# A third paired row in the down projection's fast product, and a later schedule for the output projection's first block

A Trainium2 kernel in Tile, reviewed for correctness before it was run.

## The reference

~~~python
import jax, jax.numpy as jnp
from jax import lax
import numpy as np
D_MODEL = 2048
BATCH = 1
SEQ = 256
DEPTH = 1
MEM_LEN = 256
CONV_DIM = D_MODEL // 2
CONV_KERNEL = 31
SCONV_DIM = D_MODEL // 2
SCONV_KERNEL = 3
XATTN_DIM = D_MODEL // 2
XATTN_HEADS = 4
XATTN_HEAD_DIM = XATTN_DIM // XATTN_HEADS
N_BRANCH = 3
D_FF = 4 * D_MODEL
EPS = 1e-6
IN_SIZES = (CONV_DIM, CONV_DIM, SCONV_DIM, SCONV_DIM, SCONV_DIM, XATTN_DIM, N_BRANCH * D_MODEL)
IN_DIM = int(sum(IN_SIZES))
IN_SPLITS = tuple(int(v) for v in np.cumsum(IN_SIZES)[:-1])
kernel_name = "hybrid_conformer_shortconv_memxattn_block"
def rms_norm(x, g):
    xf = x.astype(jnp.float32)
    y = xf * lax.rsqrt(jnp.mean(xf * xf, axis=-1, keepdims=True) + EPS)
    return (y * g.astype(jnp.float32)).astype(x.dtype)
def layer_norm(x, g, b):
    xf = x.astype(jnp.float32)
    mu = jnp.mean(xf, axis=-1, keepdims=True)
    var = jnp.mean(jnp.square(xf - mu), axis=-1, keepdims=True)
    y = (xf - mu) * lax.rsqrt(var + EPS)
    return (y * g.astype(jnp.float32) + b.astype(jnp.float32)).astype(x.dtype)
def causal_depthwise_conv(u, w):
    k, c = w.shape
    return lax.conv_general_dilated(
        u, w[:, None, :].astype(u.dtype),
        window_strides=(1,), padding=[(k - 1, 0)],
        dimension_numbers=("NWC", "WIO", "NWC"),
        feature_group_count=c)
def memory_cross_attention(q, mem_n, w_kv):
    b, s, _ = q.shape
    m = mem_n.shape[1]
    kv = mem_n @ w_kv
    k, v = jnp.split(kv, 2, axis=-1)
    qh = q.reshape(b, s, XATTN_HEADS, XATTN_HEAD_DIM)
    kh = k.reshape(b, m, XATTN_HEADS, XATTN_HEAD_DIM)
    vh = v.reshape(b, m, XATTN_HEADS, XATTN_HEAD_DIM)
    scale = XATTN_HEAD_DIM ** -0.5
    scores = jnp.einsum("bshd,bmhd->bhsm", qh, kh).astype(jnp.float32) * scale
    probs = jax.nn.softmax(scores, axis=-1).astype(v.dtype)
    o = jnp.einsum("bhsm,bmhd->bshd", probs, vh)
    return o.reshape(b, s, XATTN_DIM)
def hybrid_layer(x, mem, g_mix_pre, w_in, conv_a_w, conv_a_b, ln_a_g, ln_a_b, w_a_out,
                 conv_b_w, w_b_out, g_mem, w_kv, w_x_out, w_o, g_mix_post,
                 g_mlp_pre, w_up, w_down, g_mlp_post):
    b, s, d = x.shape
    h = rms_norm(x, g_mix_pre)
    proj = h @ w_in
    a_val, a_gate, sb, sc, sx, q, gates = jnp.split(proj, IN_SPLITS, axis=-1)
    a = a_val * jax.nn.sigmoid(a_gate)
    a = causal_depthwise_conv(a, conv_a_w) + conv_a_b
    a = jax.nn.silu(layer_norm(a, ln_a_g, ln_a_b))
    y_a = a @ w_a_out
    u = causal_depthwise_conv(sc * sx, conv_b_w)
    y_b = (sb * u) @ w_b_out
    mem_n = rms_norm(mem, g_mem)
    y_x = memory_cross_attention(q, mem_n, w_kv) @ w_x_out
    g = jax.nn.sigmoid(gates).reshape(b, s, N_BRANCH, d)
    merged = g[:, :, 0] * y_a + g[:, :, 1] * y_b + g[:, :, 2] * y_x
    x = x + rms_norm(merged @ w_o, g_mix_post)
    h = rms_norm(x, g_mlp_pre)
    f = jnp.square(jax.nn.relu(h @ w_up)) @ w_down
    x = x + rms_norm(f, g_mlp_post)
    return x
def setup_inputs(seed: int = 0) -> dict:
    key = jax.random.key(seed)
    ks = jax.random.split(key, 24)
    f32 = jnp.float32
    def nrm(k, shape, scale):
        return jax.random.normal(k, shape, f32) * scale
    def gain(k, shape):
        return 1.0 + 0.02 * jax.random.normal(k, shape, f32)
    L, D = DEPTH, D_MODEL
    return {
        "x": nrm(ks[0], (BATCH, SEQ, D), 1.0),
        "mem": nrm(ks[1], (BATCH, MEM_LEN, D), 1.0),
        "g_mix_pre": gain(ks[2], (L, D)),
        "w_in": nrm(ks[3], (L, D, IN_DIM), D ** -0.5),
        "conv_a_w": nrm(ks[4], (L, CONV_KERNEL, CONV_DIM), CONV_KERNEL ** -0.5),
        "conv_a_b": nrm(ks[5], (L, CONV_DIM), 0.02),
        "ln_a_g": gain(ks[6], (L, CONV_DIM)),
        "ln_a_b": nrm(ks[7], (L, CONV_DIM), 0.02),
        "w_a_out": nrm(ks[8], (L, CONV_DIM, D), CONV_DIM ** -0.5),
        "conv_b_w": nrm(ks[9], (L, SCONV_KERNEL, SCONV_DIM), SCONV_KERNEL ** -0.5),
        "w_b_out": nrm(ks[10], (L, SCONV_DIM, D), SCONV_DIM ** -0.5),
        "g_mem": gain(ks[11], (L, D)),
        "w_kv": nrm(ks[12], (L, D, 2 * XATTN_DIM), D ** -0.5),
        "w_x_out": nrm(ks[13], (L, XATTN_DIM, D), XATTN_DIM ** -0.5),
        "w_o": nrm(ks[14], (L, D, D), D ** -0.5),
        "g_mix_post": gain(ks[15], (L, D)),
        "g_mlp_pre": gain(ks[16], (L, D)),
        "w_up": nrm(ks[17], (L, D, D_FF), D ** -0.5),
        "w_down": nrm(ks[18], (L, D_FF, D), D_FF ** -0.5),
        "g_mlp_post": gain(ks[19], (L, D)),
    }
def reference(x, mem, g_mix_pre, w_in, conv_a_w, conv_a_b, ln_a_g, ln_a_b, w_a_out,
              conv_b_w, w_b_out, g_mem, w_kv, w_x_out, w_o, g_mix_post,
              g_mlp_pre, w_up, w_down, g_mlp_post):
    for l in range(DEPTH):
        x = hybrid_layer(x, mem, g_mix_pre[l], w_in[l], conv_a_w[l], conv_a_b[l],
                         ln_a_g[l], ln_a_b[l], w_a_out[l], conv_b_w[l], w_b_out[l],
                         g_mem[l], w_kv[l], w_x_out[l], w_o[l], g_mix_post[l],
                         g_mlp_pre[l], w_up[l], w_down[l], g_mlp_post[l])
    return x
_drawn_inputs = setup_inputs
def setup_inputs(seed=0):
    import zlib
    import numpy as np
    out = dict(_drawn_inputs(seed))
    spreads = {}
    factors = {'conv_a_b': 3.23,
     'ln_a_g': 28.102,
     'ln_a_b': 30.125,
     'g_mem': 8.0,
     'g_mix_post': 3.691,
     'g_mlp_pre': 13.712,
     'g_mlp_post': 18.513}
    for name, (base, spread) in spreads.items():
        noise = np.random.default_rng([zlib.crc32(name.encode()), seed]).standard_normal(out[name].shape)
        drawn = base * np.exp(spread * noise) if base else spread * noise
        out[name] = __import__('jax').numpy.asarray(drawn.astype(out[name].dtype))
    for name, factor in factors.items():
        out[name] = (out[name] * factor).astype(out[name].dtype)
    return out
~~~

## The kernel before

This version passed the check below.

~~~python
from contextlib import ExitStack
import concourse.bass as bass
import concourse.tile as tile
from concourse import mybir
from concourse.masks import make_identity
from concourse._compat import with_exitstack
F32 = mybir.dt.float32
F32R = mybir.dt.float32r
BF16 = mybir.dt.bfloat16
AF = mybir.ActivationFunctionType
ALU = mybir.AluOpType
AX = mybir.AxisListType
P = 128
D = 2048
T = 256
KD = D // P
CH = 1024
NH = 4
HD = 256
FF = 8192
EPS = 1e-6
KA = 31
KB = 3
NC5 = 512
QS = HD ** -0.5
C_AV, C_AG, C_SB, C_SC, C_SX, C_Q, C_G = 0, 1024, 2048, 3072, 4096, 5120, 6144
V_MIX, V_MEM, V_MLP = 0, 16, 32
V_CAB, V_LNG, V_LNB = 48, 56, 64
V_CBW = 72
V_CAW = 96
V_N = 96 + KA * 8
TAPS = 3
X_PAIRS = ((0, 8), (1, 9), (2, 10))
GATES = ((0, 3), (2, 3), (0, 3))
O_PAIRS = ((0, 4), (1, 5), (2, 6))
D_PAIRS = ((0, 4), (1, 5))
TQ = ((0, 0), (1, 0), (0, 1), (1, 1))
LOOK = 4
PRIO = 400
RAW = 6
@with_exitstack
def tile_hybrid_block(ctx, tc, x, head, xT, mem, memT, vecs, w_in, w_a_out, w_b_out, w_kv, w_x_out, w_o,
                      g_mix_post, w_up, w_down, g_mlp_post, out):
    nc = tc.nc
    const = ctx.enter_context(tc.tile_pool(name="const", bufs=1))
    wp = ctx.enter_context(tc.tile_pool(name="wp", bufs=2))
    big = ctx.enter_context(tc.tile_pool(name="big", bufs=13))
    sm = ctx.enter_context(tc.tile_pool(name="sm", bufs=2))
    dram = ctx.enter_context(tc.tile_pool(name="dram", bufs=1, space=bass.MemoryType.DRAM))
    ps = ctx.enter_context(tc.tile_pool(name="ps", bufs=8, space=bass.MemoryType.PSUM))
    uid = [0]
    def name(p):
        uid[0] += 1
        return f"{p}_{uid[0]}"
    def bank():
        return ps.tile([P, 512], F32, tag="bank", name=name("bank"))
    def t8(shape, dt=F32):
        return big.tile(shape, dt, tag="t8", name=name("t8"))
    def t1k(cols=T, bufs=6):
        return sm.tile([P, cols], F32, tag=f"t{cols}", name=name("s"), bufs=bufs)
    def tiny(cols, bufs=12):
        return sm.tile([P, cols], F32, tag=f"tiny{cols}", name=name("y"), bufs=bufs)
    def mm(o, a, b, start, stop):
        nc.tensor.matmul(o, a, b, start=start, stop=stop)
    units = []
    ready = []
    pace = [None]
    def plan(w, row0, col0, nk=KD, sizes=None, gain=None):
        k = 0
        got = []
        for s in sizes or [2] * (nk // 2):
            units.append((w, row0 + k * P, col0, s, None if gain is None else gain + k))
            got.append((len(units) - 1, k, s))
            k += s
        return got
    def plan_rows(w, row0, col0, nk, pairs=(), lead=2, hold=0):
        taken = [k for p in pairs for k in p]
        rows = [("row", k, None) for k in range(nk) if k not in taken]
        parts = [(4 * j + at, what, k, j) for j, (k0, k1) in enumerate(pairs)
                 for what, k, at in (("first", k0, 0), ("second", k1, 1), ("outer", k0, 4.5), ("inner", k0, 6.5))]
        parts = [p[1:] for p in sorted(parts)]
        order, among = rows[:lead], rows[lead:-1]
        for n, p in enumerate(parts):
            while n >= hold and among and (len(among) - 0.5) * (len(parts) - hold) >= (len(rows) - 1 - lead) * (len(parts) - n):
                order.append(among.pop(0))
            order.append(p)
        got = []
        for what, k, j in order + among + rows[-1:]:
            units.append((w, row0 + k * P, col0, (what, j), None))
            got.append((what, k, j, len(units) - 1))
        return got, pairs
    held = {}
    def row_tiles():
        return (wp.tile([P, 2, NC5], F32R, tag="wh", name=name("wh"), bufs=5),
                wp.tile([P, 2, NC5], F32R, tag="wl", name=name("wl"), bufs=5))
    def fetch_row(w, r0, c0, what, j):
        part = slice(0, 2)
        if what == "inner":
            raw = held.pop(("first", j))
            del held["second", j]
        else:
            raw = wp.tile([P, 2, NC5], F32, tag="raw", name=name("raw"), bufs=RAW)
        if what == "outer":
            a, b = held["first", j], held["second", j]
            nc.vector.tensor_tensor(raw[:, 0], a[:, 1], b[:, 0], ALU.add)
            nc.vector.tensor_tensor(raw[:, 1], raw[:, 0], b[:, 1], ALU.add)
        elif what != "inner":
            nc.sync.dma_start(raw, w[r0:r0 + P, c0:c0 + 2 * NC5].rearrange("p (c n) -> p c n", c=2))
            held[what, j] = raw
            if what == "first":
                part = slice(1, 2)
        h, l = row_tiles()
        nc.scalar.copy(h[:, part], raw[:, part])
        pace[0] = nc.vector.tensor_tensor(l[:, part], raw[:, part], h[:, part].bitcast(F32), ALU.subtract).ins
        if what == "first":
            nc.gpsimd.dma_start(raw[:, 1], raw[:, 0], accum_op=ALU.add)
        elif what == "second":
            nc.gpsimd.dma_start(held["first", j][:, 0], raw[:, 0], accum_op=ALU.add)
        ready.append([(h[:, q], l[:, q]) for q in range(2)])
    def fetch_next():
        w, r0, c0, s, gain = units[len(ready)]
        if isinstance(s, tuple):
            return fetch_row(w, r0, c0, *s)
        raw = wp.tile([P, s, NC5], F32, tag="raw", name=name("raw"), bufs=RAW)
        nc.sync.dma_start(raw, w[r0:r0 + s * P, c0:c0 + NC5].rearrange("(k p) n -> p k n", p=P))
        h = wp.tile([P, s, NC5], F32R, tag="wh", name=name("wh"), bufs=5)
        l = wp.tile([P, s, NC5], F32R, tag="wl", name=name("wl"), bufs=5)
        if gain is None:
            nc.scalar.copy(h, raw)
            pace[0] = nc.vector.tensor_tensor(l, raw, h.bitcast(F32), ALU.subtract).ins
        else:
            for j in range(s):
                g = vec[:, gain + j:gain + j + 1]
                nc.scalar.mul(h[:, j, :], raw[:, j, :], g)
                pace[0] = nc.vector.scalar_tensor_tensor(l[:, j, :], raw[:, j, :], g, h[:, j, :].bitcast(F32),
                                                         ALU.mult, ALU.subtract).ins
        parts = [(h[:, j, :], l[:, j, :]) for j in range(s)]
        ready.append(parts)
    def fetch(upto):
        with tc.high_priority(offset=PRIO):
            while len(ready) <= min(upto, len(units) - 1):
                fetch_next()
    taps = []
    steps = []
    def between(ntaps=TAPS):
        if steps:
            steps.pop(0)()
        with tc.issue_after(pace[0]):
            for _ in range(min(ntaps, len(taps))):
                taps.pop(0)()
    def soon():
        return tc.high_priority(offset=2 * PRIO)
    def drain():
        while steps:
            steps.pop(0)()
    def in_unit(u):
        fetch(u + LOOK)
        return ready[u]
    def mm_channels(acc, k0, nk, parts, act, low_first, ts=None):
        lo = 0 if ts is None else ts.start
        both = [b.rearrange("p (h t) -> p h t", h=2) for b in acc]
        both = both if ts is None else [b[:, :, ts] for b in both]
        acts = [act(k0 + j) if ts is None else act(k0 + j)[:, :, ts] for j in range(len(parts))]
        def high():
            for j, (wh, wl) in enumerate(parts):
                for c in range(4):
                    mm(both[c], wh[:, c * P:(c + 1) * P], acts[j], k0 + j == 0 and lo == 0, k0 + j == nk - 1)
        def low():
            for j, (wh, wl) in enumerate(parts):
                for c in range(4):
                    mm(both[c][:, 0], wl[:, c * P:(c + 1) * P], acts[j][:, 0], False, False)
        for part in (low, high) if low_first else (high, low):
            part()
    def channels_first(group, act, nk=KD, late=None):
        acc = [bank() for _ in range(4)]
        turn = {u: (len(group) - n) % 2 == 1 for n, (u, k0, s) in enumerate(group)}
        turn[group[0][0]] = False
        lists = [group]
        if late is not None:
            lag = len(late) // 2
            lists = [group[lag:]]
            for t in range(2):
                for u, k0, s in group[:lag]:
                    w = in_unit(u)
                    mm_channels(acc, k0, nk, w, act, turn[u], slice(t * P, (t + 1) * P))
                    late.pop(0)()
        for u, k0, s in lists[0]:
            w = in_unit(u)
            mm_channels(acc, k0, nk, w, act, turn[u])
            if (k0 + s) % 4 == 0:
                between()
        return acc
    def mm_tokens(b, t, k, nk, wh, wl, a, cs=slice(0, NC5)):
        ts = slice(t * P, (t + 1) * P)
        b = b[:, :cs.stop - cs.start]
        mm(b, a[:, 0, ts], wh[:, cs], k == 0, False)
        mm(b, a[:, 0, ts], wl[:, cs], False, False)
        mm(b, a[:, 1, ts], wh[:, cs], False, k == nk - 1)
    def tokens_first(group, act, nk=KD, late=None, fine=False):
        acc = [bank() for _ in range(3 if fine else 2)]
        parts = [[(acc[0], slice(0, NC5))], [(acc[1], slice(0, NC5))]]
        if fine:
            parts[1] = [(acc[1], slice(0, T)), (acc[2], slice(T, NC5))]
        def do(group, t, parts):
            for u, k0, s in group:
                w = in_unit(u)
                for j in range(s):
                    for b, cs in parts:
                        mm_tokens(b, t, k0 + j, nk, *w[j], act(k0 + j), cs)
        for unit in group if late is None else group[:-4]:
            u, k0, s = unit
            w = in_unit(u)
            for j in range(s):
                for t in range(2):
                    for b, cs in parts[t]:
                        mm_tokens(b, t, k0 + j, nk, *w[j], act(k0 + j), cs)
            if (k0 + s) % 4 == 0:
                between()
        if late is not None:
            for t in range(2):
                do(group[-4:-2], t, parts[t])
                late.pop(0)(acc)
                for part in parts[t]:
                    do(group[-2:], t, [part])
                    late.pop(0)(acc)
        return acc
    def block(rows, act, forms=None, gathered=None):
        todo = []
        rows, pairs = rows
        def tile_of(k, t):
            return lambda: [act(k)[:, i, t * P:(t + 1) * P] for i in range(2)]
        def form(j, i):
            return lambda: [f[:, j, i, :] for f in forms]
        for what, k, j, u in rows:
            if what == "row":
                todo += [(u, f"C{t + 1}{2 - q}", tile_of(k, t), q) for t, q in TQ]
            elif what == "first":
                todo.append((u, "P1", tile_of(k, 0), 1))
            elif what == "second":
                todo += [(u, "C11", tile_of(k, 0), 1), (u, "C12", form(j, 3), 0)]
            elif what == "outer":
                todo += [(u, "P6", form(j, 1), 0), (u, "C21", tile_of(pairs[j][1], 1), 1)]
            else:
                todo += [(u, "Q5", form(j, 0), 1), (u, "P7", form(j, 2), 0)]
        todo[:8] = sorted(todo[:8], key=lambda x: x[1])
        last = {x[1]: i for i, x in enumerate(todo)}
        end = max((i for c, i in last.items() if c[0] != "C"), default=None)
        acc = {}
        for i, (u, c, a, q) in enumerate(todo):
            wh, wl = in_unit(u)[q]
            ah, al = a()
            first = c not in acc
            if first:
                acc[c] = bank()
            mm(acc[c], ah, wh, first, False)
            mm(acc[c], ah, wl, False, False)
            mm(acc[c], al, wh, False, i == last[c])
            if i == end:
                with soon():
                    gathered(acc)
            if i % 8 == 7:
                between()
        return acc
    def t512():
        return sm.tile([P, NC5], F32, tag="u512", name=name("u"), bufs=3)
    def gather(acc, sums):
        p1, u2 = sums(0, 1), t512()
        nc.scalar.copy(p1, acc["P1"])
        nc.vector.tensor_tensor(u2, acc["P6"], p1, ALU.add)
        nc.vector.tensor_tensor(sums(1, 1), acc["P7"], u2, ALU.add)
        nc.vector.tensor_tensor(sums(0, 0), acc["Q5"], u2, ALU.subtract)
        nc.vector.tensor_tensor(sums(1, 0), acc["Q5"], sums(1, 1), ALU.subtract)
    def gather_add(acc, sums):
        p1, u3 = t512(), t512()
        nc.scalar.copy(p1, acc["P1"])
        nc.vector.tensor_tensor(sums(0, 1), acc["P1"], sums(0, 1), ALU.add)
        nc.vector.tensor_tensor(p1, acc["P6"], p1, ALU.add)
        nc.vector.tensor_tensor(u3, acc["P7"], p1, ALU.add)
        nc.vector.tensor_tensor(p1, acc["Q5"], p1, ALU.subtract)
        nc.vector.tensor_tensor(sums(1, 1), sums(1, 1), u3, ALU.add)
        nc.vector.tensor_tensor(u3, acc["Q5"], u3, ALU.subtract)
        nc.vector.tensor_tensor(sums(0, 0), sums(0, 0), p1, ALU.add)
        nc.vector.tensor_tensor(sums(1, 0), sums(1, 0), u3, ALU.add)
    def halves(b, dst):
        t = t1k()
        nc.scalar.copy(t, b[:, T:])
        nc.vector.tensor_tensor(dst, b[:, :T], t, ALU.add)
    def split(src, dst_h, dst_l):
        nc.scalar.copy(dst_h, src)
        nc.vector.tensor_tensor(dst_l, src, dst_h.bitcast(F32), ALU.subtract)
    def pair(tiles):
        return lambda k: tiles[k // 4][:, k % 4]
    g_gate, g_y, g_up, g_dn = {}, {}, {}, {}
    g_q = [plan(w_in, 0, C_Q + i * NC5, sizes=[1, 1] + [2] * 7 if i == 0 else None) for i in range(2)]
    g_k, g_v, g_ag, g_av = [None] * 2, [None] * 2, [None] * 2, [None] * 2
    def plan_conformer(i):
        g_ag[i] = plan(w_in, 0, C_AG + i * NC5)
        g_av[i] = plan(w_in, 0, C_AV + i * NC5)
    plan_conformer(0)
    plan_conformer(1)
    for i in range(2):
        g_k[i] = plan(w_kv, 0, i * NC5)
        g_v[i] = plan(w_kv, 0, CH + i * NC5)
    def lagged(b, w):
        for n in range(2):
            g_gate[b, n] = plan_rows(w_in, 0, C_G + b * D + n * 2 * NC5, KD, X_PAIRS[:GATES[b][n]])
            g_y[b, n] = plan_rows(w, 0, n * 2 * NC5, 8)
    g_sc, g_sx, g_sb = [], [], []
    lagged(2, w_x_out)
    for i in range(2):
        g_sc.append(plan(w_in, 0, C_SC + i * NC5))
        g_sx.append(plan(w_in, 0, C_SX + i * NC5))
        g_sb.append(plan(w_in, 0, C_SB + i * NC5))
    lagged(1, w_b_out)
    lagged(0, w_a_out)
    g_o = [plan_rows(w_o, 0, 0, KD, O_PAIRS, hold=5), None] + [plan(w_o, 0, n * NC5) for n in (2, 3)]
    for blk in range(4):
        for g in range(4):
            g_up[blk, g] = plan(w_up, 0, blk * D + g * NC5, gain=V_MLP)
        for n in range(2):
            if blk < 3 or n == 0:
                g_dn[blk, n] = plan_rows(w_down, blk * D, n * 2 * NC5, KD, D_PAIRS, lead=4)
    for n in (2, 3):
        g_dn[3, n] = plan(w_down, 3 * D, n * NC5)
    vec = const.tile([P, V_N], F32, name="vec")
    ones = const.tile([P, P], F32, name="ones")
    nc.vector.memset(ones, 1.0)
    warm = const.tile([P, 1], F32, name="warm")
    nc.scalar.activation(warm, ones[:, 0:1], AF.Square)
    raws = {}
    def load_T(src, goff, tiles, k0, n):
        if src is head:
            both = t8([P, 1 + T])
            nc.sync.dma_start(both, head)
            raw = both[:, 1:].rearrange("p (k t) -> p k t", k=1)
        else:
            raw = t8([P, n, T])
            nc.sync.dma_start(raw, src[k0 * P:(k0 + n) * P, :].rearrange("(k p) t -> p k t", p=P))
        raws.setdefault(goff, []).append(raw)
        if k0 % 4 == 0:
            tiles.append(t8([P, 4, 2, T], F32R))
        for j in range(n):
            k = k0 + j
            g = both[:, 0:1] if src is head else vec[:, goff + k:goff + k + 1]
            hl = tiles[k // 4][:, k % 4]
            nc.scalar.mul(hl[:, 0, :], raw[:, j, :], g)
            nc.vector.scalar_tensor_tensor(hl[:, 1, :], raw[:, j, :], g, hl[:, 0, :].bitcast(F32),
                                           ALU.mult, ALU.subtract)
    xt, mt = [], []
    load_T(head, V_MIX, xt, 0, 1)
    fetch_next()
    nc.sync.dma_start(vec[:, :V_CAB], vecs[:, :V_CAB])
    fetch_next()
    for k0, n, nf in ((1, 3, 1), (4, 4, 2), (8, 4, 2), (12, 4, 2)):
        load_T(xT, V_MIX, xt, k0, n)
        for _ in range(nf):
            fetch_next()
    xg, mg = pair(xt), pair(mt)
    nc.sync.dma_start(vec[:, V_CAB:], vecs[:, V_CAB:])
    ident = const.tile([P, P], F32, name="ident")
    make_identity(nc, ident)
    mhalf = const.tile([P, 2], F32, name="mhalf")
    nc.gpsimd.memset(mhalf, -0.5)
    mean = [None]
    def rsqrt_mean(ssq, n, cols=2):
        v = tiny(cols)
        mean[0] = nc.vector.tensor_scalar(v, ssq, 1.0 / n, EPS, ALU.mult, ALU.add).ins
        r = tiny(cols)
        nc.gpsimd.tensor_tensor(r, v, mhalf[:, :cols], ALU.pow)
        return r
    def over_partitions(r, dst):
        b = bank()
        for t in range(2):
            dg = t1k(P, bufs=2)
            nc.vector.tensor_scalar(dg, ident, r[:, t:t + 1], None, ALU.mult)
            mm(b[:, t * P:(t + 1) * P], ones, dg, t == 0, t == 1)
        nc.vector.tensor_copy(dst, b[:, :T])
    def square_sum(goff, j, acc):
        raw = raws[goff][j]
        nc.scalar.activation(raw, raw, AF.Square)
        d = t1k() if j else acc
        nc.vector.tensor_reduce(d, raw.rearrange("p k t -> p t k"), AX.X, ALU.add)
        if j:
            nc.vector.tensor_tensor(acc, acc, d, ALU.add)
    def token_rsqrt(acc, n):
        b = bank()
        for t in range(2):
            mm(b[:, t:t + 1], acc[:, t * P:(t + 1) * P], ones[:, 0:1], t == 0, t == 1)
        return rsqrt_mean(b[:, 0:2], n)
    qt, kt, vt, oT, r_of = [None] * 2, [None] * 2, [None] * 2, [None] * 2, {}
    rx_bc = const.tile([P, T], F32, name="rx_bc")
    rm_bc = const.tile([P, T], F32, name="rm_bc")
    qsc = const.tile([P, 2], F32, name="qsc")
    nqsc = const.tile([P, 2], F32, name="nqsc")
    def queries(i, banks):
        qt[i] = t8([P, 4, 2, T], F32R)
        for c, b in enumerate(banks):
            s = t1k()
            halves(b, s)
            split(s, qt[i][:, c, 0, :], qt[i][:, c, 1, :])
    def keys(i, banks):
        kt[i] = t8([P, 4, 2, T], F32R)
        for c, b in enumerate(banks):
            s = t1k()
            halves(b, s)
            s2 = t1k()
            nc.vector.tensor_tensor(s2, s, rm_bc, ALU.mult)
            split(s2, kt[i][:, c, 0, :], kt[i][:, c, 1, :])
    def values(i, banks):
        vt[i] = v = t8([P, 2, 2, NC5], F32R)
        rm = r_of["m"]
        for m_, b in enumerate(banks):
            nc.scalar.mul(v[:, m_, 0, :], b, rm[:, m_:m_ + 1])
            nc.vector.scalar_tensor_tensor(v[:, m_, 1, :], b, rm[:, m_:m_ + 1], v[:, m_, 0, :].bitcast(F32),
                                           ALU.mult, ALU.subtract)
    def stats_x():
        r_of["x"] = rx = token_rsqrt(rx_bc, D)
        nc.vector.tensor_scalar(qsc, rx, QS, None, ALU.mult)
        nc.vector.tensor_scalar(nqsc, rx, -QS, None, ALU.mult)
    def stats_m():
        r_of["m"] = token_rsqrt(rm_bc, D)
    def attention(i, hd):
        st = {}
        def scores():
            sc = bank()
            for t in range(2):
                ts = slice(t * P, (t + 1) * P)
                o = sc[:, t * T:(t + 1) * T]
                for c in range(2):
                    q, kk = qt[i][:, 2 * hd + c], kt[i][:, 2 * hd + c]
                    mm(o, q[:, 0, ts], kk[:, 0], t == 0 and c == 0, False)
                    mm(o, q[:, 0, ts], kk[:, 1], False, False)
                    mm(o, q[:, 1, ts], kk[:, 0], False, t == 1 and c == 1)
            mx = tiny(2)
            nc.vector.tensor_reduce(mx, sc.rearrange("p (t m) -> p t m", t=2), AX.X, ALU.max)
            nb = tiny(2)
            nc.vector.tensor_tensor(nb, mx, nqsc, ALU.mult)
            st["pr"] = pr = t1k(2 * T, bufs=2)
            z = tiny(2)
            for t in range(2):
                nc.scalar.activation(pr[:, t * T:(t + 1) * T], sc[:, t * T:(t + 1) * T], AF.Exp,
                                     bias=nb[:, t:t + 1], scale=qsc[:, t:t + 1], accum_out=z[:, t:t + 1])
            rz = tiny(2)
            nc.vector.reciprocal(rz, z)
            for t in range(2):
                nc.vector.tensor_scalar(pr[:, t * T:(t + 1) * T], pr[:, t * T:(t + 1) * T], rz[:, t:t + 1], None,
                                        ALU.mult)
        def turn():
            pT = bank()
            for t in range(2):
                for m_ in range(2):
                    nc.tensor.transpose(pT[:, m_ * T + t * P:m_ * T + (t + 1) * P],
                                        st["pr"][:, t * T + m_ * P:t * T + (m_ + 1) * P], ident)
            st["pt"] = pt = sm.tile([P, 2, 2, T], F32R, tag="pt", name=name("pt"), bufs=1)
            split(pT.rearrange("p (m t) -> p m t", m=2), pt[:, :, 0, :], pt[:, :, 1, :])
        def mix():
            pt, v = st["pt"], vt[i]
            if hd == 0:
                oT[i] = t8([P, 4, 2, T], F32R)
            banks = []
            for c in range(2):
                b = bank()
                cs = slice((2 * hd + c) * P, (2 * hd + c + 1) * P)
                mm(b, v[:, 0, 0, cs], pt[:, 0], True, False)
                mm(b[:, :T], v[:, 0, 1, cs], pt[:, 0, 0], False, False)
                mm(b[:, :T], v[:, 1, 1, cs], pt[:, 1, 0], False, False)
                mm(b, v[:, 1, 0, cs], pt[:, 1], False, True)
                banks.append(b)
            for c, b in enumerate(banks):
                s = t1k()
                halves(b, s)
                split(s, oT[i][:, 2 * hd + c, 0, :], oT[i][:, 2 * hd + c, 1, :])
        return scores, turn, mix
    a_pad = big.tile([P, 8, KA - 1 + T], F32, tag="apad", name="a_pad", bufs=1)
    nc.gpsimd.memset(a_pad[:, :, 0:KA - 1], 0.0)
    conv = t8([P, 8, T])
    def tap(c, k):
        w = vec[:, V_CAW + k * 8 + c:V_CAW + k * 8 + c + 1]
        src = a_pad[:, c, k:k + T]
        if k == 0:
            nc.vector.tensor_scalar(conv[:, c, :], src, w, vec[:, V_CAB + c:V_CAB + c + 1], ALU.mult, ALU.add)
        else:
            nc.vector.scalar_tensor_tensor(conv[:, c, :], src, w, conv[:, c, :], ALU.mult, ALU.add)
    def conformer_in(i):
        sg = t8([P, 4, T])
        for c, b in enumerate(channels_first(g_ag[i], xg)):
            s = t1k()
            halves(b, s)
            nc.vector.tensor_tensor(s, s, rx_bc, ALU.mult)
            nc.scalar.activation(s, s, AF.Sigmoid)
            nc.vector.tensor_tensor(sg[:, c, :], s, rx_bc, ALU.mult)
        for c, b in enumerate(channels_first(g_av[i], xg)):
            s = t1k()
            halves(b, s)
            nc.vector.tensor_tensor(a_pad[:, i * 4 + c, KA - 1:], s, sg[:, c, :], ALU.mult)
        taps.extend(lambda c=c, k=k: tap(c, k) for k in range(KA) for c in range(4 * i, 4 * i + 4))
    def mem_part(k):
        load_T(memT, V_MEM, mt, 4 * k, 4)
    def sq_x(*parts):
        for j in parts:
            square_sum(V_MIX, j, rx_bc)
    def sq_m(j):
        square_sum(V_MEM, j, rm_bc)
    queries(0, channels_first(g_q[0], xg))
    steps += [lambda: sq_x(0, 1), lambda: sq_x(2, 3), lambda: sq_x(4), stats_x, lambda: over_partitions(r_of["x"], rx_bc),
              lambda: mem_part(0), lambda: mem_part(1), lambda: mem_part(2), lambda: mem_part(3),
              lambda: sq_m(0), lambda: sq_m(1), lambda: sq_m(2), lambda: sq_m(3), stats_m,
              lambda: over_partitions(r_of["m"], rm_bc)]
    queries(1, channels_first(g_q[1], xg))
    conformer_in(0)
    conformer_in(1)
    drain()
    keys(0, channels_first(g_k[0], mg))
    values(0, tokens_first(g_v[0], mg))
    a0, a1 = attention(0, 0), attention(0, 1)
    steps += [lambda: None, a0[0], a1[0], a0[1], a0[2], a1[1], a1[2]]
    keys(1, channels_first(g_k[1], mg))
    values(1, tokens_first(g_v[1], mg))
    drain()
    a0, a1 = attention(1, 0), attention(1, 1)
    steps += [lambda: None, a0[0], a1[0], a0[1], a0[2], a1[1], a1[2]]
    m = [None, None]
    def quarter_sums(tiles, pairs, into):
        n = len(pairs)
        f = t8([P, n, 4, P])
        both = t8([P, 2, n, T])
        for i in range(2):
            k = pairs[0][i]
            hl = tiles[k // 4][:, k % 4:k % 4 + n]
            nc.vector.tensor_tensor(both[:, i], hl[:, :, 0, :].bitcast(F32), hl[:, :, 1, :].bitcast(F32), ALU.add)
        a11, a21, a12, a22 = (both[:, i, :, t * P:(t + 1) * P] for i in range(2) for t in range(2))
        nc.vector.tensor_tensor(f[:, :, 0, :], a21, a22, ALU.subtract)
        nc.vector.tensor_tensor(f[:, :, 1, :], f[:, :, 0, :], a11, ALU.subtract)
        nc.vector.tensor_tensor(f[:, :, 2, :], a11, a21, ALU.subtract)
        nc.vector.tensor_tensor(f[:, :, 3, :], a12, f[:, :, 1, :], ALU.add)
        fh, fl = t8([P, n, 4, P], F32R), t8([P, n, 4, P], F32R)
        split(f, fh, fl)
        into.extend([fh, fl])
    xf, of = [], []
    def gates(b, n):
        s = t8([P, 2, 2, NC5])
        acc = block(g_gate[b, n], xg, xf, lambda acc: gather(acc, lambda t, q: s[:, t, q, :]))
        with soon():
            for t, q in TQ:
                src = acc[f"C{t + 1}{2 - q}"]
                if GATES[b][n]:
                    nc.vector.tensor_tensor(s[:, t, q, :], src, s[:, t, q, :], ALU.add)
                    src = s[:, t, q, :]
                nc.scalar.activation(s[:, t, q, :], src, AF.Sigmoid, scale=r_of["x"][:, t:t + 1])
        return s
    def out_of(b, n, act, s):
        acc = block(g_y[b, n], act)
        if b == 2:
            m[n] = t8([P, 2, 2, NC5])
        for t, q in TQ:
            y, mn, sn = acc[f"C{t + 1}{2 - q}"], m[n][:, q, t, :], s[:, t, q, :]
            if b == 2:
                nc.vector.tensor_tensor(mn, y, sn, ALU.mult)
            else:
                nc.vector.tensor_tensor(sn, y, sn, ALU.mult)
                nc.vector.tensor_tensor(mn, mn, sn, ALU.add)
    def branch(b, act, behind=lambda n: None, amid=lambda n: None):
        for n in range(2):
            s = gates(b, n)
            if n == 0:
                drain()
            amid(n)
            out_of(b, n, act, s)
            behind(2 * n)
            behind(2 * n + 1)
    steps.append(lambda: quarter_sums(xt, X_PAIRS, xf))
    branch(2, pair(oT))
    uT = [None, None]
    for i in range(2):
        cx = t8([P, 4, KB - 1 + T])
        nc.gpsimd.memset(cx[:, :, 0:KB - 1], 0.0)
        for c, b in enumerate(channels_first(g_sc[i], xg)):
            s = t1k()
            halves(b, s)
            nc.vector.tensor_tensor(cx[:, c, KB - 1:], s, rx_bc, ALU.mult)
        for c, b in enumerate(channels_first(g_sx[i], xg)):
            s = t1k()
            halves(b, s)
            nc.vector.tensor_tensor(s, s, rx_bc, ALU.mult)
            nc.vector.tensor_tensor(cx[:, c, KB - 1:], cx[:, c, KB - 1:], s, ALU.mult)
        u = t8([P, 4, T])
        for c in range(4):
            for k in range(KB):
                w = vec[:, V_CBW + k * 8 + i * 4 + c:V_CBW + k * 8 + i * 4 + c + 1]
                if k == 0:
                    nc.vector.tensor_scalar(u[:, c, :], cx[:, c, 0:T], w, None, ALU.mult)
                else:
                    nc.vector.scalar_tensor_tensor(u[:, c, :], cx[:, c, k:k + T], w, u[:, c, :], ALU.mult, ALU.add)
            nc.vector.tensor_tensor(u[:, c, :], u[:, c, :], rx_bc, ALU.mult)
        banks = channels_first(g_sb[i], xg)
        uT[i] = t8([P, 4, 2, T], F32R)
        for c, b in enumerate(banks):
            s = t1k()
            halves(b, s)
            nc.vector.tensor_tensor(s, s, u[:, c, :], ALU.mult)
            split(s, uT[i][:, c, 0, :], uT[i][:, c, 1, :])
    aT = [None, None]
    ln = {}
    def every_channel(v):
        return v.rearrange("p (o t) -> p o t", o=1).broadcast_to([P, 8, T])
    def channel_sum(src):
        ln["s"] = s = t1k()
        nc.vector.tensor_reduce(s, src.rearrange("p c t -> p t c"), AX.X, ALU.add)
    def ln_mean():
        b = bank()
        mm(b[:, :T], ones, ln["s"], True, True)
        mu = t1k()
        nc.vector.tensor_scalar(mu, b[:, :T], 1.0 / CH, None, ALU.mult)
        nc.vector.tensor_tensor(conv, conv, every_channel(mu), ALU.subtract)
    def ln_square():
        sq = t8([P, 8, T])
        nc.scalar.activation(sq, conv, AF.Square)
        channel_sum(sq)
    def ln_var():
        ln["r"] = token_rsqrt(ln["s"], CH)
    def ln_scale():
        bc = t1k()
        over_partitions(ln["r"], bc)
        nc.vector.tensor_tensor(conv, conv, every_channel(bc), ALU.mult)
    def swish():
        sg = t8([P, 8, T])
        for c in range(8):
            g, bb = vec[:, V_LNG + c:V_LNG + c + 1], vec[:, V_LNB + c:V_LNB + c + 1]
            nc.scalar.activation(sg[:, c, :], conv[:, c, :], AF.Sigmoid, bias=bb, scale=g)
            nc.vector.tensor_scalar(conv[:, c, :], conv[:, c, :], g, bb, ALU.mult, ALU.add)
        nc.vector.tensor_tensor(conv, conv, sg, ALU.mult)
    def ln_out(i):
        aT[i] = t8([P, 4, 2, T], F32R)
        split(conv[:, i * 4:(i + 1) * 4, :], aT[i][:, :, 0, :], aT[i][:, :, 1, :])
    branch(1, pair(uT))
    while taps:
        taps.pop(0)()
    steps += [lambda: channel_sum(conv), ln_mean, ln_square, ln_var, ln_scale, swish, lambda: ln_out(0),
              lambda: ln_out(1)]
    merged = [None] * 4
    def turn_merged(n):
        mtile = t8([P, 4, 2, T], F32R)
        for j in range(2):
            b = bank()
            bv = b.rearrange("p (k t) -> p k t", k=2)
            for k in range(2):
                for t in range(2):
                    nc.tensor.transpose(bv[:, k, t * P:(t + 1) * P],
                                        m[n // 2][:, n % 2, t, (2 * j + k) * P:(2 * j + k + 1) * P], ident)
            split(bv, mtile[:, 2 * j:2 * j + 2, 0, :], mtile[:, 2 * j:2 * j + 2, 1, :])
        merged[n] = mtile
    def sums_for_o(n):
        if n == 1:
            steps.append(lambda: quarter_sums(merged, O_PAIRS, of))
    branch(0, lambda k: pair(aT)(k), behind=lambda n: steps.append(lambda: turn_merged(n)), amid=sums_for_o)
    xr, x2 = [], []
    gp = a_pad.rearrange("p c t -> p (c t)")[:, :D]
    nc.sync.dma_start(gp, g_mix_post.partition_broadcast(P))
    for t in range(2):
        xr.append(t8([P, D]))
        nc.sync.dma_start(xr[t], x[t * P:(t + 1) * P, :])
        x2.append(t8([P, D]))
    sso = [const.tile([P, 4], F32, name=f"sso{t}") for t in range(2)]
    ss2 = [const.tile([P, 4], F32, name=f"ss2{t}") for t in range(2)]
    ssf = [const.tile([P, 4 + t], F32, name=f"ssf{t}") for t in range(2)]
    def junk():
        return sm.tile([P, NC5], BF16, tag="junk", name=name("junk"), bufs=2)
    def after_o(n, t, b):
        ns = slice(n * NC5, (n + 1) * NC5)
        nc.scalar.activation(junk(), b, AF.Square, accum_out=sso[t][:, n:n + 1])
        nc.vector.tensor_tensor(x2[t][:, ns], b, gp[:, ns], ALU.mult)
    def row_rsqrt(ss):
        q = tiny(1)
        nc.vector.tensor_reduce(q, ss, AX.X, ALU.add)
        return rsqrt_mean(q, D, cols=1)
    h2 = [t8([P, 4, 2, T], F32R) for _ in range(4)]
    def residual(t):
        ro = row_rsqrt(sso[t])
        for n in range(4):
            ns = slice(n * NC5, (n + 1) * NC5)
            nc.vector.scalar_tensor_tensor(x2[t][:, ns], x2[t][:, ns], ro, xr[t][:, ns], ALU.mult, ALU.add)
    def turn_x2(t, n):
        b = bank()
        bv = b.rearrange("p (k t) -> p k t", k=4)
        ts = slice(t * P, (t + 1) * P)
        for k in range(4):
            kk = n * 4 + k
            nc.tensor.transpose(bv[:, k, :], x2[t][:, kk * P:(kk + 1) * P], ident)
        with soon():
            split(bv, h2[n][:, :, 0, ts], h2[n][:, :, 1, ts])
    def o_part(t, q):
        return x2[t][:, q * NC5:(q + 1) * NC5]
    acc = block(g_o[0], pair(merged), of, lambda acc: gather(acc, o_part))
    for t, q in TQ:
        nc.vector.tensor_tensor(o_part(t, q), acc[f"C{t + 1}{2 - q}"], o_part(t, q), ALU.add)
        after_o(q, t, o_part(t, q))
    for t, b in enumerate(tokens_first(g_o[2], pair(merged))):
        after_o(2, t, b)
    drain()
    def o_0a(acc):
        pass
    def o_0b(acc):
        with soon():
            after_o(3, 0, acc[0])
            residual(0)
    def o_1a(acc):
        turn_x2(0, 0)
        turn_x2(0, 1)
    def o_1b(acc):
        with soon():
            after_o(3, 1, acc[1])
            residual(1)
        turn_x2(0, 2)
        turn_x2(0, 3)
    tokens_first(g_o[3], pair(merged), late=[o_0a, o_0b, o_1a, o_1b])
    turns = [lambda n=n: turn_x2(1, n) for n in range(4)]
    r2 = tiny(2)
    r2_bc = rm_bc
    def stats_2():
        for t in range(2):
            for n in range(4):
                ns = slice(n * NC5, (n + 1) * NC5)
                nc.scalar.activation(junk(), x2[t][:, ns], AF.Square, accum_out=ss2[t][:, n:n + 1])
            q = tiny(1)
            nc.vector.tensor_reduce(q, ss2[t], AX.X, ALU.add)
            v = tiny(1)
            nc.vector.tensor_scalar(v, q, 1.0 / D, EPS, ALU.mult, ALU.add)
            nc.gpsimd.tensor_tensor(r2[:, t:t + 1], v, mhalf[:, :1], ALU.pow)
    gq = a_pad.rearrange("p c t -> p (c t)")[:, :D]
    def load_gq():
        nc.sync.dma_start(gq, g_mlp_post.partition_broadcast(P))
    x2_kept = [dram.tile([P, D], F32, tag=f"x2{t}", name=f"x2_kept{t}") for t in range(2)]
    def keep_x2():
        for t in range(2):
            nc.sync.dma_start(x2_kept[t], x2[t])
    late_rf = []
    acc2 = [t8([P, D]) for _ in range(2)]
    def after_down(blk, n, t, b, c0=0, c1=NC5):
        b = b[:, :c1 - c0]
        ns = slice(n * NC5 + c0, n * NC5 + c1)
        nc.vector.tensor_tensor(acc2[t][:, ns], b, acc2[t][:, ns], ALU.add)
        if blk == 3:
            j = n + (c0 > 0)
            nc.scalar.activation(junk()[:, c0:c1], acc2[t][:, ns], AF.Square, accum_out=ssf[t][:, j:j + 1])
            nc.vector.tensor_tensor(res[t][:, ns], acc2[t][:, ns], gq[:, ns], ALU.mult)
    def finish(t, rf, c0, c1):
        ns = slice(c0, c1)
        nc.vector.scalar_tensor_tensor(res[t][:, ns], res[t][:, ns], rf, x2[t][:, ns], ALU.mult, ALU.add)
        nc.sync.dma_start(out[t * P:(t + 1) * P, ns], res[t][:, ns])
    def down_sums(fd, j, qa, qb):
        s = t512().rearrange("p (i t) -> p i t", i=4)
        nc.vector.tensor_tensor(s[:, 0, :], qa[:, P:], qb[:, P:], ALU.subtract)
        nc.vector.tensor_tensor(s[:, 1, :], s[:, 0, :], qa[:, :P], ALU.subtract)
        nc.vector.tensor_tensor(s[:, 2, :], qa[:, :P], qa[:, P:], ALU.subtract)
        nc.vector.tensor_tensor(s[:, 3, :], qb[:, :P], s[:, 1, :], ALU.add)
        split(s, fd[:, 0, j], fd[:, 1, j])
    for blk in range(4):
        f, kept = [], []
        fd = t8([P, 2, len(D_PAIRS), 4, P], F32R)
        for g in range(4):
            first = blk == 0 and g == 0
            if first:
                steps += [stats_2, lambda: over_partitions(r2, r2_bc), keep_x2, load_gq]
            banks = channels_first(g_up[blk, g], pair(h2),
                                   late=turns if first else None)
            ft = t8([P, 4, 2, T], F32R)
            for c, b in enumerate(banks):
                s = t1k()
                halves(b, s)
                nc.vector.scalar_tensor_tensor(s, s, 0.0, r2_bc, ALU.max, ALU.mult)
                paired = c < len(D_PAIRS)
                q = (sm.tile([P, T], F32, tag="kept", name=name("q"), bufs=len(D_PAIRS)) if g == 0 and paired else t1k())
                nc.vector.tensor_tensor(q, s, s, ALU.mult)
                split(q, ft[:, c, 0, :], ft[:, c, 1, :])
                if g == 0 and paired:
                    kept.append(q)
                elif g == 1 and paired:
                    down_sums(fd, c, kept[c], q)
            f.append(ft)
        if blk == 3:
            res = [t8([P, D]) for _ in range(2)]
            for t in range(2):
                x2[t] = t8([P, D])
                nc.sync.dma_start(x2[t], x2_kept[t])
        forms = [fd[:, i] for i in range(2)]
        for n in range(2 if blk < 3 else 1):
            def part(t, q):
                return acc2[t][:, (2 * n + q) * NC5:(2 * n + q + 1) * NC5]
            acc = block(g_dn[blk, n], pair(f), forms,
                        lambda acc: gather(acc, part) if blk == 0 else gather_add(acc, part))
            for t, q in TQ:
                after_down(blk, 2 * n + q, t, acc[f"C{t + 1}{2 - q}"])
        for n in (2, 3) if blk == 3 else ():
            if n == 3:
                def none(acc):
                    pass
                def d_0(acc):
                    after_down(3, 3, 0, acc[0])
                    rf = row_rsqrt(ssf[0])
                    for n in range(3):
                        finish(0, rf, n * NC5, (n + 1) * NC5)
                    late_rf.append(rf)
                def d_1a(acc):
                    after_down(3, 3, 1, acc[1], 0, T)
                def d_1(acc):
                    after_down(3, 3, 1, acc[2], T, NC5)
                    rf = row_rsqrt(ssf[1])
                    with tc.issue_after(mean[0]):
                        finish(0, late_rf[0], 3 * NC5, D)
                    for c0, c1 in ((0, 256), (256, 768), (768, 1408), (1408, D)):
                        finish(1, rf, c0, c1)
                tokens_first(g_dn[blk, n], pair(f), late=[none, d_0, none, d_1a, d_1], fine=True)
            else:
                for t, b in enumerate(tokens_first(g_dn[blk, n], pair(f))):
                    after_down(blk, n, t, b)
def _layout(inputs):
    import numpy as np
    def arr(n):
        return np.asarray(inputs[n])
    def cols(v):
        return v.reshape(-1, P).T
    x, mem = arr("x")[0], arr("mem")[0]
    caw, cbw = arr("conv_a_w")[0], arr("conv_b_w")[0]
    vecs = np.concatenate(
        [cols(arr("g_mix_pre")[0]), cols(arr("g_mem")[0]), cols(arr("g_mlp_pre")[0]), cols(arr("conv_a_b")[0]),
         cols(arr("ln_a_g")[0]), cols(arr("ln_a_b")[0]), cols(cbw), cols(caw)], axis=1)
    head = np.concatenate([arr("g_mix_pre")[0][:P, None], x.T[:P]], axis=1)
    arrays = {"x": x, "head": head, "xT": x.T, "mem": mem, "memT": mem.T, "vecs": vecs}
    for n in ("w_in", "w_a_out", "w_b_out", "w_kv", "w_x_out", "w_o", "g_mix_post", "w_up", "w_down", "g_mlp_post"):
        arrays[n] = arr(n)[0]
    return {f"in_{n}": np.ascontiguousarray(a) for n, a in arrays.items()}
def kernel(**inputs):
    import concourse.bacc as bacc
    from concourse.bass_utils import run_bass_kernel_spmd
    arrays = _layout(inputs)
    nc = bacc.Bacc("TRN2", target_bir_lowering=False, num_devices=1)
    args = [nc.dram_tensor(n, a.shape, mybir.dt.from_np(a.dtype), kind="ExternalInput").ap()
            for n, a in arrays.items()]
    args.append(nc.dram_tensor("out_0", (T, D), F32, kind="ExternalOutput").ap())
    with tile.TileContext(nc) as tc:
        tile_hybrid_block(tc, *args)
    r = run_bass_kernel_spmd(nc, [arrays], core_ids=[0])
    return r.results[0]["out_0"].reshape(1, T, D)
~~~

## The change

The down projection now takes three row pairs instead of two through the seven-product scheme, which saves matmuls in each of its blocks. Three pairs no longer fit one 8 KiB slot, so the high and low halves of the quarter sums get a tile each. In the output projection, the transposes of the last two `merged` tiles start one step later. The pair products are issued further ahead of the plain rows, so TensorE has work while VectorE finishes the last branch.

~~~diff
--- before.py
+++ after.py
@@ -32,9 +32,9 @@
 TAPS = 3
 X_PAIRS = ((0, 8), (1, 9), (2, 10))
 GATES = ((0, 3), (2, 3), (0, 3))
 O_PAIRS = ((0, 4), (1, 5), (2, 6))
-D_PAIRS = ((0, 4), (1, 5))
+D_PAIRS = ((0, 4), (1, 5), (2, 6))
 TQ = ((0, 0), (1, 0), (0, 1), (1, 1))
 LOOK = 4
 PRIO = 400
 RAW = 6
@@ -312,9 +312,9 @@
         g_sx.append(plan(w_in, 0, C_SX + i * NC5))
         g_sb.append(plan(w_in, 0, C_SB + i * NC5))
     lagged(1, w_b_out)
     lagged(0, w_a_out)
-    g_o = [plan_rows(w_o, 0, 0, KD, O_PAIRS, hold=5), None] + [plan(w_o, 0, n * NC5) for n in (2, 3)]
+    g_o = [plan_rows(w_o, 0, 0, KD, O_PAIRS, hold=8), None] + [plan(w_o, 0, n * NC5) for n in (2, 3)]
     for blk in range(4):
         for g in range(4):
             g_up[blk, g] = plan(w_up, 0, blk * D + g * NC5, gain=V_MLP)
         for n in range(2):
@@ -689,8 +689,9 @@
         with soon():
             split(bv, h2[n][:, :, 0, ts], h2[n][:, :, 1, ts])
     def o_part(t, q):
         return x2[t][:, q * NC5:(q + 1) * NC5]
+    steps.insert(0, lambda: None)
     acc = block(g_o[0], pair(merged), of, lambda acc: gather(acc, o_part))
     for t, q in TQ:
         nc.vector.tensor_tensor(o_part(t, q), acc[f"C{t + 1}{2 - q}"], o_part(t, q), ALU.add)
         after_o(q, t, o_part(t, q))
@@ -752,12 +753,12 @@
         nc.vector.tensor_tensor(s[:, 0, :], qa[:, P:], qb[:, P:], ALU.subtract)
         nc.vector.tensor_tensor(s[:, 1, :], s[:, 0, :], qa[:, :P], ALU.subtract)
         nc.vector.tensor_tensor(s[:, 2, :], qa[:, :P], qa[:, P:], ALU.subtract)
         nc.vector.tensor_tensor(s[:, 3, :], qb[:, :P], s[:, 1, :], ALU.add)
-        split(s, fd[:, 0, j], fd[:, 1, j])
+        split(s, fd[0][:, j], fd[1][:, j])
     for blk in range(4):
         f, kept = [], []
-        fd = t8([P, 2, len(D_PAIRS), 4, P], F32R)
+        fd = [t8([P, len(D_PAIRS), 4, P], F32R) for _ in range(2)]
         for g in range(4):
             first = blk == 0 and g == 0
             if first:
                 steps += [stats_2, lambda: over_partitions(r2, r2_bc), keep_x2, load_gq]
@@ -781,13 +782,12 @@
             res = [t8([P, D]) for _ in range(2)]
             for t in range(2):
                 x2[t] = t8([P, D])
                 nc.sync.dma_start(x2[t], x2_kept[t])
-        forms = [fd[:, i] for i in range(2)]
         for n in range(2 if blk < 3 else 1):
             def part(t, q):
                 return acc2[t][:, (2 * n + q) * NC5:(2 * n + q + 1) * NC5]
-            acc = block(g_dn[blk, n], pair(f), forms,
+            acc = block(g_dn[blk, n], pair(f), fd,
                         lambda acc: gather(acc, part) if blk == 0 else gather_add(acc, part))
             for t, q in TQ:
                 after_down(blk, 2 * n + q, t, acc[f"C{t + 1}{2 - q}"])
         for n in (2, 3) if blk == 3 else ():
~~~

## The check

The check is the build for the chip, then a run in the instruction-level simulator with its race detector on. The run must end, and the outputs must be finite and agree with the reference within bounds. The ways it can end:

A. it passes
B. a data race: two accesses to the same memory (SBUF, PSUM or DRAM) that nothing orders, a PSUM bank conflict among them
C. a semaphore race: a wait that different increments can meet, or an increment or clear that is not ordered with a wait and can change what the wait sees
D. deadlock or hang: instructions wait on each other for ever, whether the build finds the cycle, the simulator stops, or the run times out
E. NaN or inf turns up in an output or on the way
F. wrong values: finite, but they differ from the reference by more than the check allows
G. a read of memory that was never written or still holds another tile's data, or an access out of bounds
H. the build refuses the kernel: no space, an operand or instruction that the hardware rules do not allow, or a check of the builder such as low-precision accumulation
I. the chip stops the program with an error

## The review, before the run

**PSUM banks in `block(g_o[0], ...)` (least trusted).** `ps` has 8 banks. The block itself needs eight accumulators: C11, C12, C21, C22, P1, P6, Q5 and P7. The P and Q banks are freed only by `gather`, traced at `i == end`. The C banks are freed after the last row.

With `hold=8` the first eight parts come with no row among them. The `todo` list is then:
- Rows 3 and 7 at i=0–7 open the four C banks.
- first0 at 8 opens P1, second0 is 9–10, first1 is 11.
- outer0 at 12–13 opens P6, second1 is 14–15.
- inner0 at 16–17 opens Q5 and P7.
- first2 is 18, outer1 19–20, second2 21–22.
- Rows 8 and 9 start at 23, row 12 starts at 43, and inner2 ends at 48 (`end`).

On entry `steps` holds `turn_merged(2)` and `turn_merged(3)`; the sums step was popped in `out_of(0, 1)`. Before, they ran after i=7 and i=15. At i=15 six banks were held and the two `bank()` calls fitted; Q5 and P7 came afterwards.

With `steps.insert(0, lambda: None)` they run after i=15 and i=23. At i=23 all eight banks are held, and `turn_merged(3)` asks for two more.

Can a bank come free early? P1 is complete after i=18, and its only reader is `nc.scalar.copy(p1, acc["P1"])`. There `p1` is `o_part(0, 1)`, so this copy is the first write of `x2[0]`, a `t8` tile. `merged[3]` is also `t8` and is first written earlier in code order, so `x2[0]` cannot take its slot before it. The P6, P7 and Q5 reads all depend on `p1`. The C banks need rows 12–15, which read `merged[3]`.

The cycle is: transpose bank → `gather` → `x2[0]` slot → `merged[3]` write → transpose bank. The build should report this as a deadlock.

**SBUF space.** `kept` grows by 1 KiB through `bufs=len(D_PAIRS)`.
- `wp` is 65,536 bytes per partition; `big` is 106,496 + 9,152.
- `const` is about 4.6 KB; `sm` is about 26.6 KB plus the tiny tiles.
- The unpadded total is about 212,528 bytes. The Trainium skill's SBUF page leaves about 208 KiB (212,992 bytes) after the descriptor scratch.
- Rounding each small tile to 32 bytes gives about 213,344, which is over. This is a real second risk and would appear at build too.

**`t8` slots (13) in the MLP.** h2 4 + acc2 2 + f 4 + fd 2 = 12. In block 3, after h2 is released, acc2 2 + f 4 + fd 2 + x2 2 + res 2 = 12. The second x2 reload may wait for an h2 slot, whose readers come earlier. Safe.

**Slot size.** Each `fd` tile is 3·4·128·4 = 6,144 bytes, under 8,192. Safe.

**Indices.** `split(s, fd[0][:, j], fd[1][:, j])` matches `form`'s `f[:, j, i, :]`. Pair (2, 6) is channel 2 of groups 0 and 1, as `down_sums` uses it. `kept` has three buffers for three live tiles. Safe.

**Reads of `merged`.** `merged[2]` is set after i=15 and first read at i=23. `merged[3]` is set after i=23 and first read at 43. No `None` is indexed while tracing. `of` is filled before the block.

**Weight buffers.** A pair's raws are released at its outer and inner units. Three pairs over `RAW = 6` already worked for `X_PAIRS`. `LOOK = 4` matches five `wh`/`wl` buffers. Safe.

**Races and semaphores.** No manual semaphores. The accumulating DMAs on raws are tracked as before. Safe.

**Numerics.** One more pair in the same high/low scheme adds little error. Every `fd` slice is written before it is read.

Chances: A 14%, B 1%, C 1%, D 53%, E 1%, F 2%, G 1%, H 26%, I 1%.
Forecast: D.

## The result

The version was refused by the build.

~~~text
ValueError: Not enough space for pool "sm" with 26.75 kb per partition, max_allocated=0 in MemoryType.SB. There was 26.25 kb per partition left
  Pool allocated at kernel.py:48
  line 841, in kernel: tile_hybrid_block(tc, *args)
~~~

## The repair

A later version passed the same check. Against the failing version:

~~~diff
--- before.py
+++ after.py
@@ -262,7 +262,7 @@
                 between()
         return acc
     def t512():
-        return sm.tile([P, NC5], F32, tag="u512", name=name("u"), bufs=3)
+        return sm.tile([P, NC5], F32, tag="u512", name=name("u"), bufs=2)
     def gather(acc, sums):
         p1, u2 = sums(0, 1), t512()
         nc.scalar.copy(p1, acc["P1"])
@@ -313,7 +313,7 @@
         g_sb.append(plan(w_in, 0, C_SB + i * NC5))
     lagged(1, w_b_out)
     lagged(0, w_a_out)
-    g_o = [plan_rows(w_o, 0, 0, KD, O_PAIRS, hold=8), None] + [plan(w_o, 0, n * NC5) for n in (2, 3)]
+    g_o = [plan_rows(w_o, 0, 0, KD, O_PAIRS, hold=5), None] + [plan(w_o, 0, n * NC5) for n in (2, 3)]
     for blk in range(4):
         for g in range(4):
             g_up[blk, g] = plan(w_up, 0, blk * D + g * NC5, gain=V_MLP)
@@ -552,13 +552,14 @@
         acc = block(g_y[b, n], act)
         if b == 2:
             m[n] = t8([P, 2, 2, NC5])
-        for t, q in TQ:
-            y, mn, sn = acc[f"C{t + 1}{2 - q}"], m[n][:, q, t, :], s[:, t, q, :]
-            if b == 2:
-                nc.vector.tensor_tensor(mn, y, sn, ALU.mult)
-            else:
-                nc.vector.tensor_tensor(sn, y, sn, ALU.mult)
-                nc.vector.tensor_tensor(mn, mn, sn, ALU.add)
+        with soon():
+            for t, q in TQ:
+                y, mn, sn = acc[f"C{t + 1}{2 - q}"], m[n][:, q, t, :], s[:, t, q, :]
+                if b == 2:
+                    nc.vector.tensor_tensor(mn, y, sn, ALU.mult)
+                else:
+                    nc.vector.tensor_tensor(sn, y, sn, ALU.mult)
+                    nc.vector.tensor_tensor(mn, mn, sn, ALU.add)
     def branch(b, act, behind=lambda n: None, amid=lambda n: None):
         for n in range(2):
             s = gates(b, n)
@@ -690,7 +691,6 @@
             split(bv, h2[n][:, :, 0, ts], h2[n][:, :, 1, ts])
     def o_part(t, q):
         return x2[t][:, q * NC5:(q + 1) * NC5]
-    steps.insert(0, lambda: None)
     acc = block(g_o[0], pair(merged), of, lambda acc: gather(acc, o_part))
     for t, q in TQ:
         nc.vector.tensor_tensor(o_part(t, q), acc[f"C{t + 1}{2 - q}"], o_part(t, q), ALU.add)
~~~

## Which parts matter

Each of these was run through the same check:

- the repair without its part at lines 316 to 316 (from `g_o = [plan_rows(w_o, 0, 0, KD, O_PAIRS, hold=8), None] + [plan(w_o, 0`) of the failing version: passed the check
- the repair without its part at lines 555 to 561 (from `for t, q in TQ:`) of the failing version: passed the check
- only the part of the repair at lines 265 to 265 (from `return sm.tile([P, NC5], F32, tag="u512", name=name("u"), bufs=3)`) of the failing version: deadlocked ("DeadlockException: Deadlock detected! / Tile bank_1335_7140 (needed by I-7141, InstMatmult from kernel.py::648) is waiting for a slot of tag 'bank' of pool 'ps' (bufs=8); all of that tag's slots are held by bank_1292_6977, bank_1296_6991, bank_1297_6998, bank_1298_7005, bank_1302_7019, bank_1311_7050, bank_1321_7091, bank_1322_7095. / Tile wh_1359_7278 (needed by I-7280, InstTensorCopy from kernel.py::129) is waiting for a slot of tag 'wh' of pool 'wp' (bufs=5); all of that tag's slots are held by wh_1341_7184, wh_1346_7212, wh_1349_7230, wh_1352_7242, w")
- the repair without its part at lines 693 to 693 (from `steps.insert(0, lambda: None)`) of the failing version: deadlocked ("DeadlockException: Deadlock detected! / Tile bank_1333_7136 (needed by I-7137, InstMatmult from kernel.py::649) is waiting for a slot of tag 'bank' of pool 'ps' (bufs=8); all of that tag's slots are held by bank_1292_6977, bank_1296_6991, bank_1297_6998, bank_1298_7005, bank_1302_7019, bank_1311_7049, bank_1321_7090, bank_1322_7094. / Tile wh_1355_7260 (needed by I-7262, InstTensorCopy from kernel.py::129) is waiting for a slot of tag 'wh' of pool 'wp' (bufs=5); all of that tag's slots are held by wh_1338_7171, wh_1341_7190, wh_1344_7202, wh_1349_7230, w")
- only the part of the repair at lines 316 to 316 (from `g_o = [plan_rows(w_o, 0, 0, KD, O_PAIRS, hold=8), None] + [plan(w_o, 0`) of the failing version: was refused by the build, as before
- only the part of the repair at lines 555 to 561 (from `for t, q in TQ:`) of the failing version: was refused by the build, as before

## Why

**The fault.** `D_PAIRS = ((0, 4), (1, 5), (2, 6))` has a second effect inside pool `sm`. The tiles of tag `kept` are allocated with `bufs=len(D_PAIRS)`, so the third pair adds a third buffer of 256 × 4 = 1,024 bytes per partition.

Per partition, `sm` now holds:
- `t256`: 6 × 1 KiB
- `t128`: 2 × 0.5 KiB
- `t512`: 2 × 2 KiB
- `u512`: 3 × 2 KiB
- `pt`: 4 KiB
- `kept`: 3 × 1 KiB
- `junk`: 2 × 1 KiB

That is 26 KiB. The tags `tiny2` and `tiny1` add 12 buffers each. Each buffer holds 8 or 4 bytes but takes 32, so together they add 768 bytes, or 0.75 KiB. The total is the tool's 26.75 kb, against 26.25 kb left.

With two `kept` buffers the same sum is 25.75 kb, which fits, and the earlier version passed. The change adds 1 KiB where only 0.5 KiB was spare.

Splitting `fd` into two tiles costs no pool space. Each is 6,144 bytes in a slot of 8 KiB. One tile of 12,288 bytes would have enlarged every `t8` slot.

**The repair.** `bufs=2` on `u512` frees 2 KiB and brings `sm` to 24.75 kb. This is a real cure: `gather_add` holds two such tiles at once, and `gather` and `down_sums` hold one each. No other line of the repair changes the size of a pool. The `hold` line alone and the `with soon():` lines alone were both refused as before.

**A second fault behind the first.** With only the `u512` line, the build deadlocks. The waiter, `bank_1335`, is needed at kernel.py::648, the transpose in `turn_merged`.

Counting `name()` calls from `bank_1292`, the first bank of `block(g_o[0], ...)`, gives the holders: C11 1292, C12 1296, C21 1297, C22 1298, P1 1302, P6 1311, Q5 1321, P7 1322. The waiter is the first bank of `turn_merged(3)`. In code order all eight holders come before it.

`steps.insert(0, lambda: None)` moves that call from after entry 15 of `todo`, with six banks held, to after entry 23, with eight held. The C banks still need rows 12 to 15, which read `merged[3]`, the result of the waiting transposes. The P and Q banks need `gather`. Its first write opens `x2[0]`, a `t8` tile, and the first write of `merged[3]`, also `t8`, comes earlier in code order. The printed message is cut off before any `t8` line, so this last link rests on the code and the slot-order rule.

The repair without the removal of the insert deadlocks at the same transpose, one line lower. The removal is therefore needed too.

**Lines not needed for the check.** The repair passed without `hold=5`. Both values of `hold` place the first six parts, up to the first `inner`, before any further row, so Q5 and P7 open at entries 16 and 17 either way. The repair also passed without `with soon():` in `out_of`. The two needed lines together, without either of these, were not run.

**Not settled.** Adding up the other pools against 208 KiB gives about 26.41 KiB left, not 26.25. The missing 160 bytes are unexplained.

## On a chip

No program came out of the build, so nothing could run on a chip. The limit is the physical size less a reserve: the Trainium skill's SBUF page gives 224 KiB per partition, with about 208 KiB usable after the descriptor scratch. What an oversized layout would do there is not shown.

## The review in hindsight

The review found both faults but chose the one that shows second. Its space item was right: "Rounding each small tile to 32 bytes gives about 213,344, which is over." It then left this as "a real second risk" at 26%, without deciding whether the rounding applies.

The rounding decides the matter. The small tiles unpadded take 144 bytes and `sm` would be 26.14 KiB, inside the 26.25 left. Padded they take 768 bytes. SBUF tiles are padded to a multiple of 32 bytes per partition, so the larger total was the one to use.

"would appear at build too" passed over which comes first. Scheduling, where slot deadlocks are found, runs on leaving `with tile.TileContext(nc) as tc:`. The space error came out of the `tile_hybrid_block(tc, *args)` call inside it. This program has both faults, and it stopped at space.

The bank trace was correct: "At i=23 all eight banks are held, and `turn_merged(3)` asks for two more." Two runs of parts of the repair deadlock at that transpose.

## What to carry to other kernels

When a constant grows, search for every `bufs=` and shape computed from it, and add up the whole pool again with each small tile at its padded size. In a nearly full SBUF the padding of the tiny tiles can decide the result. If two build faults are found, settle which check runs first: here pool space was refused before the slot deadlock could be reported. When a step that needs PSUM banks is moved later in a schedule, count the banks held at its new place.
